# A change to a kernel

A Trainium2 kernel in Tile for eight cores. Each change is traced through the code before it is run; then its result is given, and at the end why.

## The inputs

From the reference program:

~~~python
D_MODEL = 1024
BATCH = 1
SEQ = 1024
DEPTH = 1
HEAD_DIM = 64
H_GROUP = D_MODEL // 128
W_GROUP = H_GROUP * HEAD_DIM
N_GROUPS = 3
D_MIX = N_GROUPS * W_GROUP
D_IN = N_GROUPS * 4 * W_GROUP + H_GROUP
CHUNK = 64
N_LEFT_CHUNKS = 8
BAND = (N_LEFT_CHUNKS + 1) * CHUNK
REL_CLIP = 128
Q_BLOCK = 128
EPS = 1e-6
kernel_name = "hymba_style_sb_chunk_fox_hybrid"
_drawn_inputs = setup_float32
def setup_float32(seed: int = 0) -> dict:
    key = jax.random.key(0)
    ks = jax.random.split(key, 10)
    f32 = jnp.float32
    x = jax.random.normal(ks[0], (BATCH, SEQ, D_MODEL), f32)
    norm_g = 1.0 + 0.02 * jax.random.normal(ks[1], (DEPTH, D_MODEL), f32)
    w_in = jax.random.normal(ks[2], (DEPTH, D_MODEL, D_IN), f32) * D_MODEL ** -0.5
    b_forget = 3.0 + 0.5 * jax.random.normal(ks[3], (DEPTH, H_GROUP), f32)
    q_norm_ch = 1.0 + 0.02 * jax.random.normal(ks[4], (DEPTH, HEAD_DIM), f32)
    k_norm_ch = 1.0 + 0.02 * jax.random.normal(ks[5], (DEPTH, HEAD_DIM), f32)
    q_norm_fox = 1.0 + 0.02 * jax.random.normal(ks[6], (DEPTH, HEAD_DIM), f32)
    k_norm_fox = 1.0 + 0.02 * jax.random.normal(ks[7], (DEPTH, HEAD_DIM), f32)
    rel_bias = 0.5 * jax.random.normal(ks[8], (DEPTH, H_GROUP, 2 * REL_CLIP + 1), f32)
    w_out = jax.random.normal(ks[9], (DEPTH, D_MIX, D_MODEL), f32) * D_MIX ** -0.5
    return {"x": x, "norm_g": norm_g, "w_in": w_in, "b_forget": b_forget,
            "q_norm_ch": q_norm_ch, "k_norm_ch": k_norm_ch,
            "q_norm_fox": q_norm_fox, "k_norm_fox": k_norm_fox,
            "rel_bias": rel_bias, "w_out": w_out}
def setup_float32(seed=0):
    import zlib
    import numpy as np
    out = dict(_drawn_inputs(seed))
    spreads = {}
    factors = {'norm_g': 6.671,
     'q_norm_ch': 8.0,
     'k_norm_ch': 8.0,
     'q_norm_fox': 8.0,
     'k_norm_fox': 8.0,
     'rel_bias': 3.834}
    for name, (base, spread) in spreads.items():
        noise = np.random.default_rng([zlib.crc32(name.encode()), seed]).standard_normal(out[name].shape)
        drawn = base * np.exp(spread * noise) if base else spread * noise
        out[name] = __import__('jax').numpy.asarray(drawn.astype(out[name].dtype))
    for name, factor in factors.items():
        out[name] = (out[name] * factor).astype(out[name].dtype)
    return out
def setup_inputs():
    return {k: jnp.asarray(v).astype(jnp.bfloat16) for k, v in setup_float32(0).items()}
~~~

## The kernel

This version passes the check below.

~~~python
import math
import concourse.bass as bass
import concourse.tile as tile
from concourse import mybir
from concourse import replica_groups as rgs
BF = mybir.dt.bfloat16
FH = mybir.dt.float16
F32 = mybir.dt.float32
ALU = mybir.AluOpType
ACT = mybir.ActivationFunctionType
AX = mybir.AxisListType
NEG = -1.0e30
def input_shard_spec():
    return {}
def kernel(tc, ins, outs):
    nc = tc.nc
    x, w_in, w_out = ins["x"], ins["w_in"], ins["w_out"]
    out = outs[0]
    pid = nc.partition_id()
    S, D, NB = 1024, 1024, 8
    import contextlib
    with contextlib.ExitStack() as ctx:
        ctx.enter_context(nc.allow_non_contiguous_dma(reason="small strided parameter loads"))
        const = ctx.enter_context(tc.tile_pool(name="const", bufs=1))
        work = ctx.enter_context(tc.tile_pool(name="work", bufs=2))
        ps = ctx.enter_context(tc.tile_pool(name="ps", bufs=6, space=bass.MemoryType.PSUM))
        dram = ctx.enter_context(tc.tile_pool(name="dram", bufs=1, space=bass.MemoryType.DRAM))
        ET = mybir.EngineType
        MAN = {ET.Activation, ET.DVE, ET.PE, ET.Pool}
        ctx.enter_context(tc.manual_schedule(engines=MAN))
        def pst():
            return ps.tile([128, 512], F32, name="ps")
        def ptt(dt):
            return ps.tile([128, 1024], dt, name="pt", tag="pt", bufs=2)
        xall = const.tile([128, NB, D], BF, name="xall")
        xn = [xall[:, b, :] for b in range(NB)]
        wq = const.tile([128, 8, 129], BF, name="wq")
        wn = const.tile([128, 8, 256], BF, name="wn")
        wv = const.tile([128, 8, 384], BF, name="wv")
        def load_x(b, eng):
            eng.dma_start(out=xn[b], in_=x[0, b * 128:(b + 1) * 128, :])
        def load_w(dst, sec, n):
            col = pid * n + sec * 512
            nc.sync.dma_start(out=dst, in_=w_in[0, :, bass.ds(col, n)].rearrange("(k p) c -> p k c", p=128))
        gcol_b = const.tile([128, 8], BF, name="gcol_b")
        rb = const.tile([1, 257], BF, name="rb")
        load_x(0, nc.scalar)
        nc.scalar.dma_start(out=gcol_b[:], in_=ins["norm_g"][0, :].rearrange("(k p) -> p k", p=128))
        load_x(1, nc.scalar)
        load_x(2, nc.scalar)
        load_w(wq[:, :, 0:64], 0, 64)
        load_w(wq[:, :, 64:128], 1, 64)
        load_w(wq[:, :, 128:129], 12, 1)
        bfg_b = const.tile([128, 1], BF, name="bfg_b")
        nc.sync.dma_start(out=bfg_b[:], in_=ins["b_forget"][0:1, bass.ds(pid, 1)].to_broadcast([128, 1]))
        for b in range(3, 8):
            load_x(b, nc.sync)
        nc.sync.dma_start(out=rb[:], in_=ins["rel_bias"][0, bass.ds(pid, 1), :])
        for j, sec in enumerate((4, 5, 8, 9)):
            load_w(wn[:, :, 64 * j:64 * j + 64], sec, 64)
        gn_b = const.tile([128, 3], BF, name="gn_b")
        colv = lambda a: ins[a][0, :].rearrange("(p o) -> p o", o=1)
        nc.sync.dma_start(out=gn_b[0:64, 0:1], in_=colv("q_norm_ch"))
        nc.sync.dma_start(out=gn_b[64:128, 0:1], in_=colv("k_norm_ch"))
        nc.sync.dma_start(out=gn_b[0:64, 1:2], in_=colv("q_norm_fox"))
        nc.sync.dma_start(out=gn_b[0:64, 2:3], in_=colv("k_norm_fox"))
        for g in range(3):
            load_w(wv[:, :, 64 * g:64 * g + 64], 4 * g + 2, 64)
        for g in range(3):
            load_w(wv[:, :, 192 + 64 * g:192 + 64 * g + 64], 4 * g + 3, 64)
        def tri(name, dt, val_on, val_off, op, base, cm, step):
            t = const.tile([128, 128], dt, name=name)
            nc.gpsimd.memset(t[:], val_on)
            nc.gpsimd.affine_select(out=t[:], in_=t[:], pattern=[[step, 128]], compare_op=op,
                                    fill=val_off, base=base, channel_multiplier=cm)
            return t
        idb = tri("idb", BF, 1.0, 0.0, ALU.is_equal, 0, 1, -1)
        mhalf = const.tile([128, 4], F32, name="mhalf")
        nc.gpsimd.memset(mhalf[:], -0.5)
        warm = const.tile([128, 512], BF, name="warm")
        nc.vector.memset(warm[:], 0.0)
        idh = const.tile([128, 128], FH, name="idh")
        nc.vector.tensor_copy(idh[:], idb[:])
        gcol = const.tile([128, 8], F32, name="gcol")
        for _ in range(7):
            p = pst()
            nc.tensor.matmul(p[:], warm[:, 0:128], warm[:], start=True, stop=True)
        hT = const.tile([128, 8, S], BF, name="hT")
        ss = const.tile([128, 8], F32, name="ss")
        rr = const.tile([128, 8], F32, name="rr")
        e64 = const.tile([128, 8], F32, name="e64")
        ms = const.tile([128, 8], F32, name="ms")
        def stats(b):
            sq = work.tile([128, D], BF, name="sqx")
            c = slice(b, b + 1)
            nc.scalar.activation(sq[:], xn[b], ACT.Square, accum_out=ss[:, c])
        def stats1(b):
            c = slice(b, b + 1)
            nc.gpsimd.tensor_scalar(ms[:, c], ss[:, c], 1.0 / D, 1e-6, op0=ALU.mult, op1=ALU.add)
            nc.gpsimd.tensor_tensor(rr[:, c], ms[:, c], mhalf[:, 0:1], op=ALU.pow)
        def stats2():
            nc.gpsimd.tensor_scalar(e64[:], ms[:], 64e-6, None, op0=ALU.mult)
        def xT(b):
            p = ptt(BF)
            for k in range(8):
                nc.tensor.transpose(p[:, k * 128:(k + 1) * 128], xn[b][:, k * 128:(k + 1) * 128], idb[:])
            nc.vector.tensor_copy(hT[:, :, b * 128:(b + 1) * 128], p[:].rearrange("p (k t) -> p k t", k=8))
        wqs = const.tile([128, 8, 129], FH, name="wqs")
        wns = const.tile([128, 8, 256], FH, name="wns")
        wvs = const.tile([128, 8, 384], FH, name="wvs")
        def scale_w(dst, src, ks=range(8), eng=None):
            for k in ks:
                if eng is None:
                    nc.vector.tensor_scalar(dst[:, k, :], src[:, k, :], gcol[:, k:k + 1], None, op0=ALU.mult)
                else:
                    eng.activation(dst[:, k, :], src[:, k, :], ACT.Copy, scale=gcol[:, k:k + 1])
        qk = {n: const.tile([66, S], FH, name=n) for n in ("qS", "kS", "qC", "kC", "qF", "kF")}
        qS, kS, qC, kC, qF, kF = (qk[n] for n in ("qS", "kS", "qC", "kC", "qF", "kF"))
        nS = const.tile([128, 8, 144], FH, name="nS")
        fl = const.tile([128, 8], F32, name="fl")
        bfg = const.tile([128, 1], F32, name="bfg")
        vg = const.tile([128, 8, 384], FH, name="vg")
        vv = vg[:, :, 0:192].rearrange("p b (g c) -> p b g c", g=3)
        nln2 = const.tile([128, 1], F32, name="nln2")
        nc.vector.memset(nln2[:], -math.log(2.0))
        sg = const.tile([128, 8, 192], F32, name="sg")
        def proj_sb(b):
            p = pst()
            for k in range(8):
                nc.tensor.matmul(p[:, 0:129], hT[:, k, b * 128:(b + 1) * 128], wqs[:, k, :],
                                 start=(k == 0), stop=(k == 7))
            nc.vector.tensor_scalar(nS[:, b, 0:129], p[:, 0:129], rr[:, b:b + 1], None, op0=ALU.mult)
        def sb_T(b):
            pt = pst()
            pv_ = pt[:].bitcast(FH) if hasattr(pt[:], "bitcast") else pt[:]
            for j in range(2):
                nc.tensor.transpose(pv_[:, j * 128:(j + 1) * 128], nS[:, b + j, 0:128], idh[:])
            cs = slice(b * 128, (b + 2) * 128)
            nc.vector.tensor_scalar(qS[0:64, cs], pv_[0:64, 0:256], -0.125, None, op0=ALU.mult)
            nc.scalar.activation(kS[0:64, cs], pv_[64:128, 0:256], ACT.Copy)
        pre = const.tile([128, 8], F32, name="fpre")
        zero8 = const.tile([128, 8], F32, name="zero8")
        def fox_scan():
            nc.scalar.activation(fl[:], nS[:, :, 128], ACT.Softplus, scale=-1.0, bias=bfg[:])
            nc.vector.memset(pre[:, 0:1], 0.0)
            nc.vector.tensor_tensor_scan(pre[:, 1:8], fl[:, 0:7], zero8[:, 0:7], 0.0, op0=ALU.add, op1=ALU.add)
        def fox_cum():
            p = pst()
            nc.tensor.matmul(p[:, 0:8], ucum[:], fl[:], start=True, stop=False)
            nc.tensor.matmul(p[:, 0:8], onesf[:], pre[:], start=False, stop=True)
            nc.vector.tensor_copy(nn[:, :, 256], p[:, 0:8])
            nc.vector.tensor_tensor(nn[:, :, 257], p[:, 0:8], nn[:, :, 256], op=ALU.subtract)
        st = {}
        nn = const.tile([128, 8, 272], FH, name="nn")
        def proj_norm(b):
            p = pst()
            for k in range(8):
                nc.tensor.matmul(p[:, 0:256], hT[:, k, b * 128:(b + 1) * 128], wns[:, k, :],
                                 start=(k == 0), stop=(k == 7))
            sq = work.tile([128, 256], F32, name="sqh")
            nc.scalar.activation(sq[:], p[:, 0:256], ACT.Square)
            st["q", b] = (p, sq)
        def norm_red(b):
            p, sq = st["q", b]
            r = work.tile([128, 8], F32, name="rsh", bufs=4)
            nc.vector.tensor_reduce(r[:, 0:4], sq[:].rearrange("p (g c) -> p g c", g=4), axis=AX.X, op=ALU.add)
            nc.gpsimd.tensor_scalar(r[:, 4:8], r[:, 0:4], e64[:, b:b + 1], None, op0=ALU.add)
            nc.gpsimd.tensor_tensor(r[:, 4:8], r[:, 4:8], mhalf[:], op=ALU.pow)
            st["n", b] = (p, r)
        def norm_mul(b):
            p, r = st["n", b]
            n = nn[:, b, :]
            nc.vector.tensor_tensor(n[:, 0:256].rearrange("p (g c) -> p g c", g=4),
                                    p[:, 0:256].rearrange("p (g c) -> p g c", g=4),
                                    r[:, 4:8].unsqueeze(2).to_broadcast([128, 4, 64]), op=ALU.mult)
        pN = {}
        def norm_T(b):
            n = nn[:, b, :]
            j = b % 2
            if j == 0:
                pN[b // 2] = (ptt(FH), ptt(FH))
            pc, pf = pN[b // 2]
            nc.tensor.transpose(pc[:, j * 128:(j + 1) * 128], n[:, 0:128], idh[:])
            nc.tensor.transpose(pf[0:66, j * 128:(j + 1) * 128], n[:, 128:194], idh[:])
            nc.tensor.transpose(pf[0:66, 256 + j * 128:256 + (j + 1) * 128], n[:, 192:258], idh[:])
        def norm_ev(b):
            pc, pf = pN[b // 2]
            cs = slice((b - 1) * 128, (b + 1) * 128)
            nc.scalar.activation(qC[0:64, cs], pc[0:64, 0:256], ACT.Copy, scale=gn[0:64, 0:1])
            nc.scalar.activation(kC[0:64, cs], pc[64:128, 0:256], ACT.Copy, scale=gn[64:128, 0:1])
            nc.vector.tensor_scalar(qF[0:64, cs], pf[0:64, 0:256], gn[0:64, 1:2], None, op0=ALU.mult)
            nc.vector.tensor_scalar(kF[:, cs], pf[0:66, 256:512], gn[0:66, 2:3], None, op0=ALU.mult)
        def proj_v(b):
            p = pst()
            for k in range(8):
                nc.tensor.matmul(p[:, 0:384], hT[:, k, b * 128:(b + 1) * 128], wvs[:, k, :],
                                 start=(k == 0), stop=(k == 7))
            if b % 2:
                nc.vector.tensor_scalar(vg[:, b, :], p[:, 0:384], rr[:, b:b + 1], None, op0=ALU.mult)
            else:
                nc.scalar.activation(vg[:, b, :], p[:, 0:384], ACT.Copy, scale=rr[:, b:b + 1])
        def gate(b):
            th = work.tile([128, 192], F32, name="th")
            nc.scalar.activation(th[:], vg[:, b, 192:384], ACT.Tanh, scale=0.5)
            nc.vector.scalar_tensor_tensor(sg[:, b, :], th[:], 1.0, vg[:, b, 192:384], op0=ALU.add, op1=ALU.mult)
        def c0_of(hf, kb):
            return max(0, kb * 128 - hf * 512)
        nkb = lambda hf: 4 * hf + 4
        lp, wsb = {}, {}
        for hf in range(2):
            lp[hf] = const.tile([128, nkb(hf), 512], FH, name=f"lp{hf}")
            wsb[hf] = const.tile([128, nkb(hf), 512], BF, name=f"wsb{hf}")
        def sb_soft(hf, kb):
            c0 = c0_of(hf, kb)
            p = pst()
            q0 = hf * 512
            nc.tensor.matmul(p[:, c0:512], kS[:, kb * 128:(kb + 1) * 128], qS[:, q0 + c0:q0 + 512],
                             start=True, stop=True)
            nc.scalar.activation(lp[hf][:, kb, c0:512], p[:, c0:512], ACT.Softplus, scale=-1.0)
            if kb >= 4 * hf:
                d = lp[hf][:, kb, c0:c0 + 128]
                nc.gpsimd.affine_select(out=d, in_=d, pattern=[[1, 128]], compare_op=ALU.is_gt,
                                        fill=0.0, base=0, channel_multiplier=-1)
        sufs = {hf: const.tile([128, nkb(hf), 512], FH, name=f"suf{hf}") for hf in range(2)}
        def sb_suf(hf, kb):
            if kb == 0:
                return
            ns = sufs[hf]
            c0 = c0_of(hf, kb)
            if kb == nkb(hf) - 1:
                nc.vector.tensor_copy(ns[:, kb, c0:512], lp[hf][:, kb, c0:512])
            else:
                cp = c0_of(hf, kb + 1)
                nc.vector.tensor_tensor(ns[:, kb, cp:512], ns[:, kb + 1, cp:512], lp[hf][:, kb, cp:512], op=ALU.add)
                if cp > c0:
                    nc.vector.tensor_copy(ns[:, kb, c0:cp], lp[hf][:, kb, c0:cp])
        def sb_w(hf, kb):
            last = kb == nkb(hf) - 1
            c0 = c0_of(hf, kb)
            p = pst()
            q0 = hf * 512
            nc.tensor.matmul(p[:, c0:512], kS[:, kb * 128:(kb + 1) * 128], qS[:, q0 + c0:q0 + 512],
                             start=True, stop=False)
            if kb >= 4 * hf:
                nc.tensor.matmul(p[:, c0:c0 + 128], idb[:], mkq[:], start=False, stop=False)
            nc.tensor.matmul(p[:, c0:512], uinc[:], lp[hf][:, kb, c0:512], start=False, stop=last)
            if not last:
                cp = c0_of(hf, kb + 1)
                nc.tensor.matmul(p[:, cp:512], onesb[:], sufs[hf][:, kb + 1, cp:512], start=False, stop=True)
            nc.scalar.activation(wsb[hf][:, kb, c0:512], p[:, c0:512], ACT.Exp, scale=-1.0, bias=nln2[:])
        def chunks_of(i, fox):
            if fox:
                return [list(range(c, min(c + 4, i + 1))) for c in range(0, i + 1, 4)]
            lo = max(0, i - 4)
            if i - lo == 4:
                return [[lo], list(range(lo + 1, i + 1))]
            return [list(range(lo, i + 1))]
        def att_z(i, fox):
            kt, qt = (kF, qF) if fox else (kC, qC)
            ch = chunks_of(i, fox)
            m = work.tile([128, 4], F32, name="mx", bufs=6)
            tiles = []
            for ci, bl in enumerate(ch):
                n = len(bl) * 128
                p = pst()
                adds = []
                for j, kb in enumerate(bl):
                    d = i - kb
                    cs = slice(j * 128, (j + 1) * 128)
                    if fox:
                        if d == 0:
                            adds.append((cs, idb[:], mc_qk[:]))
                    elif d == 1:
                        adds.append((slice(j * 128, (j + 2) * 128), idh[:], bb[:]))
                    elif d == 0 and j == 0:
                        adds.append((cs, idh[:], bb[:, 128:256]))
                    elif d == 4:
                        adds.append((cs, idb[:], mh4[:]))
                nc.tensor.matmul(p[:, 0:n], qt[:, i * 128:(i + 1) * 128], kt[:, bl[0] * 128:bl[0] * 128 + n],
                                 start=True, stop=not adds)
                for ai, (cs, l, r) in enumerate(adds):
                    nc.tensor.matmul(p[:, cs], l, r, start=False, stop=ai == len(adds) - 1)
                nc.vector.tensor_reduce(m[:, ci:ci + 1], p[:, 0:n], axis=AX.X, op=ALU.max, negate=True)
                tiles.append((p, n))
            if len(ch) == 2:
                nc.vector.tensor_tensor(m[:, 0:1], m[:, 0:1], m[:, 1:2], op=ALU.min)
            st[i, fox] = (m, tiles)
        den = const.tile([128, 8, 2], F32, name="den")
        def att_e(i, fox):
            m, tiles = st[i, fox]
            pr = work.tile([128, 1024], BF, name="pr", bufs=3)
            d = den[:, i, (1 if fox else 0):(2 if fox else 1)]
            o = 0
            for ci, (p, n) in enumerate(tiles):
                acc = d if ci == 0 else m[:, 2:3]
                nc.scalar.activation(pr[:, o:o + n], p[:, 0:n], ACT.Exp, bias=m[:, 0:1], accum_out=acc)
                o += n
            st["e", i, fox] = (pr, o, m, len(tiles))
        def att_t(i, fox):
            pr, o, m, nt = st["e", i, fox]
            d = den[:, i, (1 if fox else 0):(2 if fox else 1)]
            pt = ptt(BF)
            for j in range(o // 128):
                nc.tensor.transpose(pt[:, j * 128:(j + 1) * 128], pr[:, j * 128:(j + 1) * 128], idb[:])
            if nt == 2:
                nc.vector.tensor_tensor(d, d, m[:, 2:3], op=ALU.add)
            nc.vector.reciprocal(d, d)
            pT = work.tile([128, 1024], BF, name="pT", bufs=4)
            if fox:
                nc.vector.tensor_scalar(pT[:, 0:o], pt[:, 0:o], 0.5, None, op0=ALU.mult)
            else:
                nc.scalar.activation(pT[:, 0:o], pt[:, 0:o], ACT.Copy, scale=0.5)
            st[i, fox] = pT
        PIECES = [[4, 5], [6, 7], [2, 3], [0, 1]]
        piece_of = {i: (pi, pc.index(i)) for pi, pc in enumerate(PIECES) for i in pc}
        mixed = [const.tile([128, len(pc), 192], BF, name=f"mixed{pi}") for pi, pc in enumerate(PIECES)]
        def pv(i):
            hf = i // 4
            late = i < 3
            if not late:
                for g in range(2):
                    gg = sg[:, i, 64 + 64 * g:128 + 64 * g]
                    nc.gpsimd.tensor_scalar(gg, gg, den[:, i, g:g + 1], None, op0=ALU.mult)
            cs = slice((i - 4 * hf) * 128, (i + 1 - 4 * hf) * 128)
            p = pst()
            for kb in range(i + 1):
                nc.tensor.matmul(p[:, 0:64], wsb[hf][:, kb, cs], vv[:, kb, 0, :], start=(kb == 0), stop=(kb == i))
            for fox in (False, True):
                pT = st[i, fox]
                lo = 0 if fox else max(0, i - 4)
                oc = slice(128, 192) if fox else slice(64, 128)
                for kb in range(lo, i + 1):
                    nc.tensor.matmul(p[:, oc], pT[:, (kb - lo) * 128:(kb - lo + 1) * 128],
                                     vv[:, kb, 2 if fox else 1, :], start=(kb == lo), stop=(kb == i))
            pi, j = piece_of[i]
            if late:
                nc.vector.tensor_tensor(mixed[pi][:, j, 0:64], p[:, 0:64], sg[:, i, 0:64], op=ALU.mult)
                for g in range(2):
                    c = slice(64 + 64 * g, 128 + 64 * g)
                    nc.vector.scalar_tensor_tensor(mixed[pi][:, j, c], p[:, c], den[:, i, g:g + 1], sg[:, i, c],
                                                   op0=ALU.mult, op1=ALU.mult)
            else:
                nc.vector.tensor_tensor(mixed[pi][:, j, :], p[:, 0:192], sg[:, i, :], op=ALU.mult)
        wo = const.tile([128, 12, D], BF, name="wo")
        ng = [8 // len(pc) for pc in PIECES]
        xr = [const.tile([128, 1024 // g], BF, name=f"xr{pi}") for pi, g in enumerate(ng)]
        recv = [const.tile([16 * len(pc), 8, 192], BF, name=f"recv{pi}") for pi, pc in enumerate(PIECES)]
        oall, p0 = [], 0
        for pc in PIECES:
            oall.append(xall[p0:p0 + 16 * len(pc), :, :])
            p0 += 16 * len(pc)
        RG = [list(range(8))]
        def late_loads():
            for g in range(3):
                for b2 in range(2):
                    i0 = 3 * b2 + g
                    t0, h = i0 // 2, i0 % 2
                    src = w_out[0, g * 512:(g + 1) * 512, :].rearrange("(a b c) n -> b c a n", b=2, c=64)
                    nc.sync.dma_start(out=wo[h * 64:h * 64 + 64, t0:t0 + 10:3, :], in_=src[b2])
            for pi, pc in enumerate(PIECES):
                w = 1024 // ng[pi]
                n = 16 * len(pc)
                for g in range(ng[pi]):
                    xs = x[0, pc[0] * 128:(pc[-1] + 1) * 128, g * w:(g + 1) * w].rearrange("(m r) f -> r m f", r=8)
                    nc.sync.dma_start(out=xr[pi][g * n:(g + 1) * n, :],
                                      in_=xs[bass.ds(pid, 1)].rearrange("o m f -> (o m) f"))
        cc_ = []
        def open_exchanges():
            cc_.append(ctx.enter_context(tc.collective(
                replica_groups=RG, shared_outs=[r[:] for r in recv] + [xall[:]], sems=2 * len(PIECES))))
        def exchange(pi):
            cc = cc_[0]
            s0 = cc.sems[pi]
            inc = cc.remote_dma_broadcast_einops(recv[pi][:], mixed[pi][:], remote_sem=s0,
                                                 rearrange="R (p S) b f -> S (b p) R f", sizes={"S": 8})
            cc.wait_inc(s0, inc, acquire=[recv[pi][:]])
        mTs = {}
        def out_T(pi):
            M = 16 * len(PIECES[pi])
            rv = recv[pi][:].rearrange("p r f -> p (r f)")
            mTs[pi] = []
            for h in range(2):
                p = ptt(BF)
                mT = const.tile([128, 6, M], BF, name=f"mT{pi}{h}")
                for t in range(6):
                    c = (6 * h + t) * 128
                    nc.tensor.transpose(p[:, t * M:(t + 1) * M], rv[:, c:c + 128], idb[0:M, 0:M])
                if h == 0:
                    nc.vector.tensor_copy(mT[:].rearrange("p t m -> p (t m)"), p[:, 0:6 * M])
                else:
                    nc.scalar.activation(mT[:].rearrange("p t m -> p (t m)"), p[:, 0:6 * M], ACT.Copy)
                mTs[pi].append(mT)
        pps = {}
        def out_proj(pi, t0, t1):
            M = 16 * len(PIECES[pi])
            G, W = ng[pi], 1024 // ng[pi]
            if t0 == 0:
                pps[pi] = pst()
            pp = pps[pi]
            for t in range(t0, t1):
                for n in range(G):
                    nc.tensor.matmul(pp[M * n:M * n + M, 0:W], mTs[pi][t // 6][:, t % 6, :], wo[:, t, n * W:(n + 1) * W],
                                     start=(t == 0), stop=(t == 11), tile_position=(0, M * n))
            if t1 < 12:
                return
            ob = const.tile([128, W], BF, name=f"ob{pi}")
            nc.vector.tensor_tensor(ob[:], pp[:, 0:W], xr[pi][:], op=ALU.add)
            gather(pi, ob)
        def gather(pi, ob):
            cc = cc_[0]
            s1 = cc.sems[len(PIECES) + pi]
            for arm in tc.SwitchCoreId([ET.Pool], n=128):
                rank = arm.logical % 8
                base = arm.logical - rank
                phys = [rgs.logical_to_physical_core_id(base + r, arm.node_id_4) for r in range(8)]
                to = rgs.PhysicalAddress.from_phys(phys[0], node_id=arm.node_id_4)
                masks = [rgs.get_dma_mask_from_physical(p, phys[0]) for p in phys]
                W, n = 1024 // ng[pi], 16 * len(PIECES[pi])
                moves = [([bass.Src(ob[g * n:(g + 1) * n, :])],
                          [bass.Dst(oall[pi][:, rank, g * W:(g + 1) * W], rid=to.rid, pnc=to.pnc, write_sem=s1.sem)])
                         for g in range(ng[pi])]
                cc.remote_dma_fused([bass.RemoteDMATransfer(dma_engine_mask=masks[rank], pieces=moves)])
                if rank == 0:
                    cc.wait_inc(s1, sum(bin(m).count("1") for m in masks), acquire=[oall[pi]])
            pc = PIECES[pi]
            dst = out[0, pc[0] * 128:(pc[-1] + 1) * 128, :].rearrange("(m r) f -> m r f", r=8)
            n = 16 * len(pc)
            if pi < len(PIECES) - 1:
                nc.sync.dma_start(out=dst, in_=oall[pi])
            else:
                nc.sync.dma_start(out=dst[0:n // 2], in_=oall[pi][0:n // 2])
                nc.scalar.dma_start(out=dst[n // 2:n], in_=oall[pi][n // 2:n])
        def ctri(t, val_on, val_off, op, base, cm, step):
            nc.gpsimd.memset(t[:], val_on)
            nc.gpsimd.affine_select(out=t[:], in_=t[:], pattern=[[step, 128]], compare_op=op,
                                    fill=val_off, base=base, channel_multiplier=cm)
        uinc = const.tile([128, 128], FH, name="uinc")
        ucum = const.tile([128, 128], F32, name="ucum")
        onesf = const.tile([128, 128], F32, name="onesf")
        onesb = const.tile([128, 128], FH, name="onesb")
        flip = const.tile([128, 128], FH, name="flip")
        mkq = const.tile([128, 128], BF, name="mkq")
        mc_qk = const.tile([128, 128], BF, name="mc_qk")
        mh4 = const.tile([128, 128], BF, name="mh4")
        gn = const.tile([128, 3], F32, name="gn")
        rbc = const.tile([1, 1], F32, name="rbc")
        ext = const.tile([1, 512], FH, name="ext")
        extd = dram.tile([1, 512], FH, name="extd")
        tt = const.tile([128, 256], FH, name="tt")
        bb = const.tile([128, 256], FH, name="bb")
        nc.vector.memset(ext[:], 0.0)
        for n in ("qS", "kS", "qC", "kC"):
            nc.vector.memset(qk[n][64:66, :], 0.0)
        build = [
            lambda: ctri(uinc, 1.0, 0.0, ALU.is_ge, 0, 1, -1),
            lambda: ctri(ucum, 1.0 / 64, 0.0, ALU.is_ge, 0, -1, 1),
            lambda: (nc.gpsimd.memset(onesf[:], 1.0 / 64), nc.gpsimd.memset(onesb[:], 1.0)),
            lambda: nc.gpsimd.memset(qF[64:66, :], 64.0),
            lambda: nc.gpsimd.memset(gn[64:66, 1:3], 1.0),
            lambda: ctri(flip, 1.0, 0.0, ALU.is_equal, -127, 1, 1),
            lambda: ctri(mkq, 0.0, -NEG, ALU.is_gt, 0, -1, 1),
            lambda: ctri(mc_qk, 0.0, NEG, ALU.is_ge, 0, 1, -1),
            lambda: (nc.gpsimd.memset(mh4[:], 0.0), nc.gpsimd.memset(mh4[64:128, 0:64], NEG)),
        ]
        def load_bias():
            nc.vector.tensor_copy(rbc[:], rb[:, 256:257])
            nc.vector.tensor_scalar(ext[:, 0:257], rb[:], rbc[:], None, op0=ALU.subtract)
            nc.sync.dma_start(out=extd[:], in_=ext[:])
            e0 = extd[0:1, 1:2]
            nc.sync.dma_start(out=tt[:], in_=bass.AP(tensor=e0.tensor, offset=e0.offset, ap=[[1, 128], [1, 256]]))
        def build_bb():
            p = pst()
            nc.tensor.matmul(p[:, 0:128], tt[:, 128:256], flip[:], start=True, stop=True)
            nc.tensor.matmul(p[:, 128:256], tt[:, 0:128], flip[:], start=True, stop=True)
            nc.vector.tensor_copy(bb[:], p[:, 0:256])
            nc.vector.memset(bb[0:64, 192:256], -60000.0)
        def gains():
            nc.vector.tensor_copy(gn[0:64, 0:2], gn_b[0:64, 0:2])
            nc.vector.tensor_scalar(gn[64:128, 0:1], gn_b[64:128, 0:1], 8.0, None, op0=ALU.mult)
            nc.vector.tensor_scalar(gn[0:64, 2:3], gn_b[0:64, 2:3], 8.0, None, op0=ALU.mult)
        soft0 = [(0, kb) for kb in range(3, -1, -1)]
        soft1 = [(1, kb) for kb in range(7, -1, -1)]
        scr = const.tile([1, 2], F32, name="scr")
        for f in build:
            f()
        for b in range(4):
            stats(b)
        for b in range(8):
            xT(b)
            stats1(b)
            if b < 3:
                stats(b + 4)
            if b == 2:
                nc.vector.tensor_copy(gcol[:], gcol_b[:])
                scale_w(wqs, wq)
                nc.vector.tensor_scalar(bfg[:], bfg_b[:], -1.0, None, op0=ALU.mult)
                for _ in range(6):
                    p = pst()
                    nc.tensor.matmul(p[:], warm[:, 0:128], warm[:], start=True, stop=True)
            if b >= 3:
                proj_sb(b - 3)
            if b in (5, 7):
                sb_T(b - 5)
            if b == 5:
                stats(7)
        nc.scalar.activation(scr[:, 0:1], bfg[0:1, :], ACT.Softplus)
        stats2()
        proj_sb(5)
        scale_w(wns, wn, range(1))
        proj_sb(6)
        scale_w(wns, wn, range(1, 3))
        proj_sb(7)
        scale_w(wns, wn, range(3, 8))
        sb_soft(*soft0[0])
        sb_soft(*soft0[1])
        sb_T(4)
        proj_norm(0)
        sb_T(6)
        norm_red(0)
        load_bias()
        late_loads()
        nc.vector.memset(zero8[:], 0.0)
        gains()
        fox_scan()
        proj_norm(1)
        sb_soft(*soft0[2])
        sb_soft(*soft0[3])
        fox_cum()
        pend = []
        todo = list(soft1)
        for u in range(2, 9):
            if u >= 3:
                norm_mul(u - 3)
            norm_red(u - 1)
            for h in pend:
                sb_suf(*h)
            if u == 8:
                build_bb()
            if u >= 5:
                scale_w(wvs, wv, range(2 * u - 10, 2 * u - 9), nc.scalar if u in (6, 7) else None)
                scale_w(wvs, wv, range(2 * u - 9, 2 * u - 8))
            if u < 8:
                proj_norm(u)
            if u >= 3:
                norm_T(u - 3)
                if u % 2 == 0:
                    norm_ev(u - 3)
            now = [todo.pop(0) for _ in range(0 if u == 8 else 2 if u in (5, 7) else 1)]
            for h in now:
                sb_soft(*h)
            pend = now
            if u == 8:
                nc.scalar.activation(scr[:, 1:2], scr[:, 0:1], ACT.Exp)
        norm_mul(6)
        norm_mul(7)
        def NT():
            norm_T(6)
            norm_T(7)
            norm_ev(7)
        units = [(i, fox) for i in (4, 5, 6, 7, 3, 2, 1, 0) for fox in (False, True)]
        V = lambda b: (lambda: proj_v(b))
        W = lambda hf, kb: (lambda: sb_w(hf, kb))
        G = lambda b: (lambda: gate(b))
        P = lambda i: (lambda: pv(i))
        X = lambda pi: (lambda: exchange(pi))
        C = lambda pi, t0, t1: (lambda: out_proj(pi, t0, t1))
        OT = lambda pi: (lambda: out_T(pi))
        U = lambda: [sb_suf(*h) for h in soft0]
        fill = {
            0: [NT, W(1, 7), W(1, 6), W(1, 5), W(1, 4)],
            1: [W(1, 3), W(1, 2), V(1)],
            2: [W(1, 1), W(1, 0), V(2), V(4)],
            3: [V(3), U, G(4)],
            4: [P(4), V(5), W(0, 3)],
            5: [W(0, 2), V(6), G(5)],
            6: [P(5), X(0), W(0, 1), W(0, 0), G(6)],
            7: [P(6), V(7)],
            8: [G(7), OT(0), G(3)],
            9: [P(7), X(1), G(2)],
            10: [C(0, 0, 6), G(1)],
            11: [P(3), C(0, 6, 9), G(0)],
            12: [C(0, 9, 12), OT(1)],
            13: [P(2), X(2), C(1, 0, 3)],
            14: [C(1, 3, 6)],
            15: [P(1), C(1, 6, 9)],
        }
        open_exchanges()
        proj_v(0)
        att_z(*units[0])
        nz, ne = 1, 0
        for u in range(len(units)):
            if ne <= u:
                att_e(*units[u])
                ne = u + 1
            if u == 0:
                for f in fill[u]:
                    f()
            ahead = u + 2 if u < 8 else u + 3
            while nz < min(ahead, len(units)):
                att_z(*units[nz])
                nz += 1
            if u > 0:
                for f in fill[u]:
                    f()
            if u >= 8 and ne < len(units):
                att_e(*units[ne])
                ne += 1
            att_t(*units[u])
        pv(0)
        exchange(3)
        out_proj(1, 9, 12)
        out_T(2)
        out_proj(2, 0, 12)
        out_T(3)
        out_proj(3, 0, 12)
~~~

## The check

Each version is built for the chip and then run in the instruction-level simulator with its race detector on. The run must end, and the outputs must be finite and agree with the reference within bounds. A version can fail by a data race, a semaphore race, a deadlock, NaN or inf, wrong values, a read of memory that it has not written, or a refusal by the build. The simulator fills memory that was never written with NaN and refuses most reads of bytes that still belong to an earlier tile. Tile gives a tile its slot at its first write; tiles of one tag take their slots in the order in which the code first writes them, while other ready work may be reordered; a deadlock over slots is found when the kernel is built.

## Change 1, to the kernel above

~~~diff
--- before.py
+++ after.py
@@ -33,28 +33,27 @@
         def ptt(dt):
             return ps.tile([128, 1024], dt, name="pt", tag="pt", bufs=2)
         xall = const.tile([128, NB, D], BF, name="xall")
-        xn = [xall[:, b, :] for b in range(NB)]
+        hT = const.tile([128, 8, S], BF, name="hT")
         wq = const.tile([128, 8, 129], BF, name="wq")
         wn = const.tile([128, 8, 256], BF, name="wn")
         wv = const.tile([128, 8, 384], BF, name="wv")
-        def load_x(b, eng):
-            eng.dma_start(out=xn[b], in_=x[0, b * 128:(b + 1) * 128, :])
-        def load_w(dst, sec, n):
+        def load_x(b):
+            nc.sync.dma_start_transpose(out=hT[:, :, b * 128:(b + 1) * 128], in_=x[0, b * 128:(b + 1) * 128, :])
+        def load_w(dst, sec, n, eng=nc.sync):
             col = pid * n + sec * 512
-            nc.sync.dma_start(out=dst, in_=w_in[0, :, bass.ds(col, n)].rearrange("(k p) c -> p k c", p=128))
+            eng.dma_start(out=dst, in_=w_in[0, :, bass.ds(col, n)].rearrange("(k p) c -> p k c", p=128))
         gcol_b = const.tile([128, 8], BF, name="gcol_b")
         rb = const.tile([1, 257], BF, name="rb")
-        load_x(0, nc.scalar)
+        bfg_b = const.tile([128, 1], BF, name="bfg_b")
+        load_x(0)
+        load_x(1)
+        load_w(wq[:, :, 0:64], 0, 64, nc.scalar)
         nc.scalar.dma_start(out=gcol_b[:], in_=ins["norm_g"][0, :].rearrange("(k p) -> p k", p=128))
-        load_x(1, nc.scalar)
-        load_x(2, nc.scalar)
-        load_w(wq[:, :, 0:64], 0, 64)
-        load_w(wq[:, :, 64:128], 1, 64)
-        load_w(wq[:, :, 128:129], 12, 1)
-        bfg_b = const.tile([128, 1], BF, name="bfg_b")
-        nc.sync.dma_start(out=bfg_b[:], in_=ins["b_forget"][0:1, bass.ds(pid, 1)].to_broadcast([128, 1]))
-        for b in range(3, 8):
-            load_x(b, nc.sync)
+        load_w(wq[:, :, 64:128], 1, 64, nc.scalar)
+        load_w(wq[:, :, 128:129], 12, 1, nc.scalar)
+        nc.scalar.dma_start(out=bfg_b[:], in_=ins["b_forget"][0:1, bass.ds(pid, 1)].to_broadcast([128, 1]))
+        for b in range(2, 8):
+            load_x(b)
         nc.sync.dma_start(out=rb[:], in_=ins["rel_bias"][0, bass.ds(pid, 1), :])
         for j, sec in enumerate((4, 5, 8, 9)):
             load_w(wn[:, :, 64 * j:64 * j + 64], sec, 64)
@@ -82,29 +81,33 @@
         idh = const.tile([128, 128], FH, name="idh")
         nc.vector.tensor_copy(idh[:], idb[:])
         gcol = const.tile([128, 8], F32, name="gcol")
-        for _ in range(7):
+        for _ in range(14):
             p = pst()
             nc.tensor.matmul(p[:], warm[:, 0:128], warm[:], start=True, stop=True)
-        hT = const.tile([128, 8, S], BF, name="hT")
-        ss = const.tile([128, 8], F32, name="ss")
         rr = const.tile([128, 8], F32, name="rr")
         e64 = const.tile([128, 8], F32, name="e64")
         ms = const.tile([128, 8], F32, name="ms")
+        st = {}
+        onec = const.tile([128, 1], BF, name="onec")
+        nc.vector.memset(onec[:], 1.0)
         def stats(b):
-            sq = work.tile([128, D], BF, name="sqx")
-            c = slice(b, b + 1)
-            nc.scalar.activation(sq[:], xn[b], ACT.Square, accum_out=ss[:, c])
+            sq = work.tile([128, 8, 128], BF, name="sqx", bufs=3)
+            h = hT[:, :, b * 128:(b + 1) * 128]
+            if b % 2:
+                nc.vector.tensor_tensor(sq[:], h, h, op=ALU.mult)
+            else:
+                nc.scalar.activation(sq[:], h, ACT.Square)
+            st["x", b] = sq
         def stats1(b):
             c = slice(b, b + 1)
-            nc.gpsimd.tensor_scalar(ms[:, c], ss[:, c], 1.0 / D, 1e-6, op0=ALU.mult, op1=ALU.add)
+            sq = st["x", b]
+            p = pst()
+            for k in range(8):
+                nc.tensor.matmul(p[:, 0:1], sq[:, k, :], onec[:], start=(k == 0), stop=(k == 7))
+            nc.vector.tensor_scalar(ms[:, c], p[:, 0:1], 1.0 / D, 1e-6, op0=ALU.mult, op1=ALU.add)
             nc.gpsimd.tensor_tensor(rr[:, c], ms[:, c], mhalf[:, 0:1], op=ALU.pow)
         def stats2():
             nc.gpsimd.tensor_scalar(e64[:], ms[:], 64e-6, None, op0=ALU.mult)
-        def xT(b):
-            p = ptt(BF)
-            for k in range(8):
-                nc.tensor.transpose(p[:, k * 128:(k + 1) * 128], xn[b][:, k * 128:(k + 1) * 128], idb[:])
-            nc.vector.tensor_copy(hT[:, :, b * 128:(b + 1) * 128], p[:].rearrange("p (k t) -> p k t", k=8))
         wqs = const.tile([128, 8, 129], FH, name="wqs")
         wns = const.tile([128, 8, 256], FH, name="wns")
         wvs = const.tile([128, 8, 384], FH, name="wvs")
@@ -150,7 +153,6 @@
             nc.tensor.matmul(p[:, 0:8], onesf[:], pre[:], start=False, stop=True)
             nc.vector.tensor_copy(nn[:, :, 256], p[:, 0:8])
             nc.vector.tensor_tensor(nn[:, :, 257], p[:, 0:8], nn[:, :, 256], op=ALU.subtract)
-        st = {}
         nn = const.tile([128, 8, 272], FH, name="nn")
         def proj_norm(b):
             p = pst()
@@ -364,6 +366,7 @@
                     xs = x[0, pc[0] * 128:(pc[-1] + 1) * 128, g * w:(g + 1) * w].rearrange("(m r) f -> r m f", r=8)
                     nc.sync.dma_start(out=xr[pi][g * n:(g + 1) * n, :],
                                       in_=xs[bass.ds(pid, 1)].rearrange("o m f -> (o m) f"))
+            nc.sync.dma_start(out=xall[:], in_=x[0].rearrange("(p b) d -> p b d", p=128))
         cc_ = []
         def open_exchanges():
             cc_.append(ctx.enter_context(tc.collective(
@@ -483,26 +486,18 @@
         scr = const.tile([1, 2], F32, name="scr")
         for f in build:
             f()
-        for b in range(4):
-            stats(b)
+        nc.vector.tensor_copy(gcol[:], gcol_b[:])
+        scale_w(wqs, wq)
+        nc.vector.tensor_scalar(bfg[:], bfg_b[:], -1.0, None, op0=ALU.mult)
+        stats(0)
         for b in range(8):
-            xT(b)
+            if b + 1 < 8:
+                stats(b + 1)
             stats1(b)
-            if b < 3:
-                stats(b + 4)
-            if b == 2:
-                nc.vector.tensor_copy(gcol[:], gcol_b[:])
-                scale_w(wqs, wq)
-                nc.vector.tensor_scalar(bfg[:], bfg_b[:], -1.0, None, op0=ALU.mult)
-                for _ in range(6):
-                    p = pst()
-                    nc.tensor.matmul(p[:], warm[:, 0:128], warm[:], start=True, stop=True)
-            if b >= 3:
-                proj_sb(b - 3)
-            if b in (5, 7):
-                sb_T(b - 5)
-            if b == 5:
-                stats(7)
+            if b < 5:
+                proj_sb(b)
+            if b in (3, 5):
+                sb_T(b - 3)
         nc.scalar.activation(scr[:, 0:1], bfg[0:1, :], ACT.Softplus)
         stats2()
         proj_sb(5)
~~~

### Trace

1. The diff in order.
 - Loads: `xn` goes. `hT` is created early and filled by `nc.sync.dma_start_transpose`, eight blocks. Three `load_w` calls and the `bfg_b` load move to `nc.scalar`, with `pid` in the `load_w` and `bfg_b` addresses.
 - Warm-up: 7 matmuls become 14, tag `ps`. `ss` goes; `onec` and an earlier `st` arrive.
 - `stats` squares `hT` into `sqx` (bufs 3). `stats1` sums by matmul into a `ps` bank, and DVE writes `ms`. `xT` goes.
 - `late_loads` gains a load of `x` into `xall`.
 - Main loop: `gcol`, `wqs`, `bfg` come first; `proj_sb(b)` runs at trip b below 5; `sb_T` runs at b = 3 and 5; the six mid-loop warm-up matmuls go.

2. Transpose shape and legality. For block b the source is 128 tokens by 1024 features, bf16, in DRAM; the destination is `hT[:, :, b*128:(b+1)*128]`, [128, 8, 128]. The Trainium skill's DMA page asks for HWDGE, an SBUF destination, a 2-byte dtype, partitions a multiple of 16, and 32-byte alignment. SP is HWDGE, bf16 is 2 bytes, there are 128 rows, and block offsets are 256 b bytes with a k step of 2048 bytes. All hold. The removed `xT` placed feature k*128+p of token t at `hT[p, k, t]`. A transpose of [128, 1024] yields feature rows 0 to 1023, which split over 128 partitions as (k p) in the same way. The builder's treatment of a three-dimensional destination is not printed; the natural reading agrees with `w_in`'s `(k p) c -> p k c`.

3. Could two transposing streams corrupt each other? The same skill page warns that transposes from two descriptor streams in flight together do so. All eight calls are on `nc.sync`, and no other DMA transpose exists; the ACT loads are plain copies. One stream, so that hazard is absent.

4. Transposes beside remote traffic. Sends come from `exchange(0)` on, whose `mixed[0]` depends on projections of all eight blocks, and hence on all of `hT`. Tile serializes crossbar transposes against remote-DMA sends. As to arrivals, a peer's broadcast comes late in that peer's own work, and the collective opens after this core's loop in code order. The Pool queue has by then the `pow` for `rr[7]`, which needs block 7's transpose. Nothing printed lets a data write of `exchange` or `gather` meet a transpose.

5. Is `hT` written before it is read, and by whom? `stats(0)` on ACT reads block 0, `stats(1)` on DVE block 1, `proj_sb(b)` on PE block b. Each follows its transpose in code and Tile derives the semaphore. The blocks are disjoint column ranges, and no later writer touches `hT`.

6. Arithmetic of `stats1`. `sq[:, k, :]` is [128 features, 128 tokens] as stationary operand and `onec` is [128, 1]; the output is [128 tokens, 1], eight steps with start at k = 0 and stop at k = 7. The sum over 1024 features lands on the token's partition, which is what `rr[:, b:b+1]` scales in `proj_sb`. The squares are rounded to bf16, about 2^-9 relative each and averaged over 1024 terms; the accumulation is fp32. The old path kept fp32 in the accumulator, so the change in `ms` is far below bf16 noise. `ms` is read from PSUM by DVE, which is legal; the old Pool instruction could not have read it. `stats2` on Pool reads `ms` after DVE's eight writes, ordered by Tile.

7. Slots of `sqx`. Order of first writes: sq0, sq1, (sum 0), sq2, (sum 1), sq3. At sq3 slot 0 must be free, and sum 0 precedes it in PE order. At the last trip only sq7 is pending. No wait leads back to itself.

8. PSUM tags. `ps` 6 plus `pt` 2 is eight banks. The 14 warm-up tiles have only PE writes, so a slot's reuse waits only on PE. In the loop each trip takes one bank for the sum, one for `proj_sb`, sometimes one for `sb_T`; each is evacuated by DVE or ACT in the same trip. At b = 3, DVE order is `ms[3]`, `nS[3]`, `qS`; PE order is sum 3, proj 3, transposes. DVE needs earlier PE work and Pool's `rr[3]`, which follows DVE's `ms[3]`; PE needs earlier DVE work. No cycle.

9. Could DVE's early `scale_w(wqs, wq)` block what it needs? It waits for `gcol_b` and `wq`, all ACT-queue loads issued before any ACT compute. They need nothing from DVE. `onec`'s memset comes after `idh`, which waits on Pool's `idb`; Pool waits on nobody there.

10. Order of `sb_T`. `sb_T(0)` at b = 3 reads `nS` 0 and 1; `sb_T(2)` at b = 5 reads 2 and 3, made at trips 2 and 3. `sb_soft(0, 3)` needs columns 0 to 511, written by those two. Blocks 5 to 7 follow the loop, then `sb_T(4)` and `sb_T(6)`, before `soft1` reads them. `bfg` is ready before the Softplus into `scr`.

11. `pid` on ACT. `nc.partition_id()` is called without naming an engine, and the expression `pid * n + sec * 512` is lowered per engine. How the value reaches ACT is not printed; this remains a small build risk.

12. `xall`. It is now first written by the `late_loads` DMA: 1024 rows as `(p b)`, 128 by 8, matching [128, 8, 1024]. Could it land after a peer's gather writes on rank 0? `open_exchanges` follows in code and lists `xall[:]` in `shared_outs`, so the collective's readiness takes in the pending write as it formerly took in the `xn` loads. The load's contents are never read; `oall` is read only after `wait_inc` with acquire.

13. Space. Growth is one `sqx` slot, 2048 bytes, and `onec`, padded, less `ss`. Const adds to about 179,330 bytes, work with three `sqx` to 24,288: about 203,600 of about 212,800. It fits with about 9 KiB left.

14. Leftovers. `ss` and `xn` have no remaining readers. `idb` is still built and used. The first `ptt` is now in `norm_T`, whose readers take only transposed regions.

15. No fault was found. The riskiest new access is the three-dimensional transpose into `hT`, closed by the destination `hT[:, :, b * 128:(b + 1) * 128]` matching the old layout, on one SP stream. Next is the late `xall` load, closed by `shared_outs=[r[:] for r in recv] + [xall[:]]`. The forecast is a pass, with residual doubt on the builder's view of these two and of `pid` on ACT.

Verdict before the run: it passes the check (chance of passing: 79 in 100).

### Result

The version passed the check.

## Why change 1 passed

A near version read memory that it had not written, or went out of bounds:

~~~text
concourse.bass_interp.WorkerFailure: Worker process crashed during simulation: 2 (exit code 1), 3 (exit code 1), 4 (exit code 1), 5 (exit code 1), 6 (exit code 1), 7 (exit code 1), 8 (exit code 1)
Worker 2 raised RuntimeError: Attempt to read data for sbuf tensor xall_114 (id: 6) accessed memory that's uninitialized
(The other workers' errors are in this exception's `raised`, and on stderr.)
~~~

From that version to this one:

~~~diff
--- before.py
+++ after.py
@@ -367,4 +367,5 @@
                     nc.sync.dma_start(out=xr[pi][g * n:(g + 1) * n, :],
                                       in_=xs[bass.ds(pid, 1)].rearrange("o m f -> (o m) f"))
+            nc.sync.dma_start(out=xall[:], in_=x[0].rearrange("(p b) d -> p b d", p=128))
         cc_ = []
         def open_exchanges():
~~~

The place to break was the read of `xall` on the cores that receive no gather. `gather` sends every piece to `phys[0]`, and `cc.wait_inc(s1, ...)` stands under `if rank == 0:`. The stores `nc.sync.dma_start(out=dst, in_=oall[pi])`, and the split pair for the last piece, stand outside the arms, so all eight cores read `oall`, which is a slice of `xall`.

In the passing kernel the `load_x` calls wrote x into `xall`, so the other seven cores copied defined bytes. This change sends x into `hT` instead and takes that writer away. The line `nc.sync.dma_start(out=xall[:], in_=x[0].rearrange("(p b) d -> p b d", p=128))` is the replacement.

The near version differs by that line alone. Its message names `xall_114` as uninitialized on worker 2 and lists workers 2 to 8 as crashed. Worker 1 is not listed, likely the core that receives the gather.

On the receiving core, `shared_outs` holds `xall[:]` and the load precedes `open_exchanges()` in the code, which likely keeps peer writes after it; the pass agrees. The deciding rule, that a `dma_start` may not read SBUF bytes never written, is the checker's and shows in the message. What a chip does is not run.

The trace in hindsight. The forecast was right, but the deciding access was misread in step 12: "The load's contents are never read". Seven cores read them through `oall[pi]`. The same step's "`oall` is read only after `wait_inc` with acquire" is true of the order but does not help there: outside the `rank == 0` arm no data arrives, and the join only pads the count.

Step 6's "`ms` is read from PSUM by DVE" names the wrong tile: DVE reads the sum `p` from PSUM and writes `ms` in SBUF. Step 8's bank for `proj_sb` in each trip holds only for trips 0 to 4.

Step 10: "`sb_soft(0, 3)` needs columns 0 to 511" is false. `c0_of(0, 3)` is 384, so it reads columns 384 to 511.

Step 13: "about 179,330" recounts to 179,596 unpadded; with 24,288 that is 203,884, leaving about 8,900 bytes before padding.

The pass settles, for build and simulator, the doubts about the three-dimensional transpose destination (step 2, on unprinted builder behaviour) and about `pid` on ACT (step 11).

To carry over. When a change stops loading a buffer that is reused later as a gather destination, list every core that reads the buffer and check that each still has a writer, especially cores outside the arm that receives the gather.
